# A change to a kernel

A Trainium2 kernel in raw Bass. Each change is traced through the code before it is run; then its result is given, and at the end why.

## The inputs

From the reference program:

~~~python
D_MODEL = 1024
BATCH = 1
SEQ = 1024
DEPTH = 1
DEC_BATCH = 8
DEC_SEQ = 8
PAST_LEN = 8192
PAGE_SIZE = 128
N_BRANCH = 4
W_BR = D_MODEL // 2
POOL_WINDOWS = (2, 4, 8, 16)
N_POOL_GROUPS = 4
POOL_GW = W_BR // N_POOL_GROUPS
POOL_PREV = max(POOL_WINDOWS) - 1
SCONV_K = 3
CCONV_K = 31
CHUNK = 128
N_SGU_GROUPS = 4
SGU_GW = W_BR // N_SGU_GROUPS
N_MEM = 256
N_XHEADS = 4
XHEAD_DIM = D_MODEL // N_XHEADS
D_FF = 4 * D_MODEL
EPS = 1e-6
SPLIT_POINTS = (W_BR, 2 * W_BR, 3 * W_BR, 4 * W_BR, 6 * W_BR, 8 * W_BR)
PROJ_W = 8 * W_BR + N_BRANCH * D_MODEL
kernel_name = 'gated_parallel_pool_conv_sgu_conformer_decoder_step'
~~~

The reference program's inputs, by name, type and shape:

~~~text
x_prompt: float32 [1, 1024, 1024]
x_sample: float32 [8, 8, 1024]
state_pool: float32 [1, 8, 15, 512]
state_sconv: float32 [1, 8, 2, 512]
state_cconv: float32 [1, 8, 30, 512]
cache_mem_k: float32 [1, 8, 256, 4, 256]
cache_mem_v: float32 [1, 8, 256, 4, 256]
mem_prompt: float32 [1, 256, 1024]
norm_mix_g: float32 [1, 1024]
w_in: float32 [1, 1024, 8192]
pool_w: float32 [1, 4, 128, 128]
pool_scale: float32 [1, 512]
sconv_w: float32 [1, 3, 512]
sgu_ln_g: float32 [1, 512]
sgu_ln_b: float32 [1, 512]
sgu_w: float32 [1, 4, 128, 128]
sgu_b: float32 [1, 4, 128]
cconv_w: float32 [1, 31, 512]
cconv_b: float32 [1, 512]
cconv_ln_g: float32 [1, 512]
cconv_ln_b: float32 [1, 512]
w_branch: float32 [1, 4, 512, 1024]
b_gate: float32 [1, 4, 1024]
w_mix_out: float32 [1, 1024, 1024]
norm_x_g: float32 [1, 1024]
norm_mem_g: float32 [1, 1024]
w_xq: float32 [1, 1024, 1024]
w_xk: float32 [1, 1024, 1024]
w_xv: float32 [1, 1024, 1024]
w_xo: float32 [1, 1024, 1024]
norm_ffn_g: float32 [1, 1024]
w_ff1: float32 [1, 1024, 4096]
w_ff2: float32 [1, 4096, 1024]
norm_f_g: float32 [1024]
~~~

## The kernel

This version passes the check below. Parts that the changes do not touch are left out, as marked.

~~~python
import itertools
from contextlib import ExitStack
import concourse.bass as bass
from concourse import mybir
F32 = mybir.dt.float32
F32R = mybir.dt.float32r
ALU = mybir.AluOpType
ACT = mybir.ActivationFunctionType
AX_X = mybir.AxisListType.X
P = 128
D_MODEL = 1024
SEQ = 1024
DEC_B, DEC_L = 8, 8
N_SAMPLE = DEC_B * DEC_L
T = SEQ + N_SAMPLE
W_BR = 512
KT = D_MODEL // P
# ... lines 18 to 32 left out
TILE = T * 4
REGION = KT * TILE
# ... lines 35 to 75 left out
HT = T // 2
HC = HT // 2
HALVES = [slice(0, HT), slice(HT, T)]
# ... lines 79 to 125 left out
    last, table = {b: None for b in range(4)}, {}
    used = {b: b - 4 for b in range(4)}
    for n in range(7 * U1 + T2):
        at = divmod(n, 7) if n < 7 * U1 else n - 7 * U1
        count = 3 if n < 7 else 4 if n < 7 * U1 + T2 - PAIRS else 2
        b = min(range(count), key=lambda b: used[b])
        table[at] = (b, last[b])
        last[b], used[b] = at, n
    return table
BANKS = bank_pairs()
ATTEND = {min(4 * G + 6 + 2 * dt, 34 + dt): (G, dt) for G in range(8) for dt in range(2)}
K_BANKS = [6, 7, 4, 5]
Z_LANES = 3
TAPS_D = {3: 7, 4: 6, 5: 7, 6: 6, 7: 5, 12: 3, 14: 6, 16: 5, 18: 6, 21: 4}
TAPS_CU = [(1, 8), (1, 9), (1, 9), (1, 9)]
TAPS_A = [6, 6, 5, 3]
TAPS_B = [4, 6]
assert sum(TAPS_D.values()) + sum(sum(t) for t in TAPS_CU) + sum(TAPS_A + TAPS_B) == CT * CCONV_K
class Chain:
    def __init__(self, eng, sem):
        self.eng, self.sem, self.n = eng, sem, 0
    def link(self, ins):
        self.n += 1
        ins.then_inc(self.sem, 1)
        self.eng.wait_ge(self.sem, self.n)
def build(nc, a, o, scratch):
    ctx = ExitStack()
    with ctx:
        _build(nc, a, o, scratch, ctx)
def _build(nc, a, o, scratch, ctx):
    base = nc.sbuf_base + (-nc.sbuf_base) % 32
    def at(name, shape, offset, dt=F32):
        return nc.alloc_sbuf_tensor_at(name, shape, dt, offset=base + offset)
    def S(name):
        return ctx.enter_context(nc.semaphore(name))
    Q = [REGION * i for i in range(5)]
    R1 = Q[2]
    o_w = 5 * REGION
    o_t = o_w + 6 * 4096
    o_c = o_t + 3 * TILE
    w_raw = at("w_raw", [P, 2, 1024], o_w)
    w_hi = at("w_hi", [P, 2, 1024], o_w + 8192, F32R)
    w_lo = at("w_lo", [P, 2, 1024], o_w + 16384, F32R)
    tmp = [at(f"tmp{i}", [P, T], o_t + i * TILE) for i in range(3)]
    ident = at("ident", [P, P], o_c)
    vec_b = at("vec_b", [P, VB_N * 4], o_c + 512)
    ones = at("ones", [P, 1], o_c + 768)
    assert o_c + 800 <= nc.sbuf_usable_end - base
    h_hi = at("h_hi", [P, KT, T], Q[0], F32R)
    h_lo = at("h_lo", [P, KT, T], Q[1], F32R)
    x_res = at("x_res", [P, KT, T], Q[0])
    xs_hi = at("xs_hi", [P, KT, T], Q[1], F32R)
    xs_lo = at("xs_lo", [P, KT, T], Q[2], F32R)
    area = {p: Q[1] + i * 4 * 2 * HT * 4 for p, i in {1: 0, 6: 1, 5: 2, 2: 4, 7: 5, 3: 6, 4: 7}.items()}
    opnd = {p: at(f"opnd{p}", [P, PAIRS, 2, HT], area[p], F32R) for p in ORDER}
    o_s = Q[1] + 3 * 4 * 2 * HT * 4
    slot_at = {1: o_s, 6: o_s + 4096, 5: o_s + 8192, 2: o_s + 12288,
               7: o_w + 16384, 3: o_w + 12288, 4: o_w + 20480}
    slot = {p: at(f"slot{p}", [P, 2, PAIRS, P], slot_at[p], F32R) for p in ORDER}
    opnd_f = {p: at(f"opnd_f{p}", [P, PAIRS, 2, HT], area[p]) for p in ORDER}
    slot_f = {p: at(f"slot_f{p}", [P, 2, PAIRS, P], slot_at[p]) for p in ORDER}
    raw1 = {b: at(f"raw1_{b}", [P, PAIRS, P], o_w + 2048 * i) for i, b in enumerate(("A11", "A12", "A21", "A22"))}
    raw2_at = {"A11": [o_w + 4096 * q for q in range(4)], "A12": [o_w + 16384] + [o_t + 4096 * q for q in range(3)],
# ... lines 189 to 195 stand in the diff
    br_hi = [at(f"br_hi{i}", [P, CT, T], Q[3 - i], F32R) for i in range(2)]
    br_lo = [at(f"br_lo{i}", [P, CT, T], Q[3 - i] + CT * TILE, F32R) for i in range(2)]
    mv_hi = at("mv_hi", [P, KT, T], Q[3], F32R)
    mv_lo = at("mv_lo", [P, KT, T], Q[4], F32R)
    slots_d = at("slots_d", [P, 5, EXT_D], R1)
    xn = at("xn", [P, 2, 1024], R1)
    fbuf = at("fbuf", [P, 2, 1024], R1 + 8192)
    ws_raw = at("ws_raw", [P, HEADS, P], R1 + 16384)
    bd_raw = at("bd_raw", [N_SAMPLE, HEADS, N_SAMPLE], R1 + 18432)
    cc_raw = at("cc_raw", [120, 2, W_BR], R1 + 19456)
    pl_raw = at("pl_raw", [120, W_BR], R1 + 23552)
    oA = R1 + 27200
    xring = at("xring", [P, 4, 1024], oA)
    ext_a = at("ext_a", [P, 2, EXT_A], oA)
    sums = at("sums", [P, 2, EXT_A], oA + 9792)
    pooled = at("pooled", [P, T], oA + 19584)
    mem_hi = at("mem_hi", [P, KT, N_MEM], oA + 16384, F32R)
    mem_lo = at("mem_lo", [P, KT, N_MEM], oA + 24576, F32R)
    kv_out = at("kv_out", [P, MT, W_BR], oA + 12288)
    tail_d = at("tail_d", [N_SAMPLE, 2, W_BR], oA + 8192)
    tail_a = at("tail_a", [N_SAMPLE, 2, W_BR], oA + 23936)
    tail_b = at("tail_b", [N_SAMPLE, 2, W_BR], oA)
    v_out = at("v_out", [N_SAMPLE, W_BR], oA)
    oV = R1 + 59968
    v_tok = at("v_tok", [P, 9, W_BR], oV)
    b_h = at("b_h", [P, T], Q[4])
    ext_b = at("ext_b", [P, EXT_B], Q[4] + TILE)
    oR = R1 + 78464
    vring = at("vring", [P, 2, T], oR)
    oring = at("oring", [P, 2, T], oR + 2 * TILE)
    prod = at("prod", [P, DEC_B, DEC_L, CCONV_K], oR + 2 * TILE)
    oK = oR + 4 * TILE
    ws_t = at("ws_t", [P, HEADS, P], oK)
    bd_t = at("bd_t", [N_SAMPLE, HEADS, N_SAMPLE], oK + 2048)
    st_pool = at("st_pool", [P, CT, 120], oK + 3072)
    st_sc = at("st_sc", [P, CT, 16], oK + 4992)
    vec_a = at("vec_a", [P, VA_N * 4], oK + 5248)
    pool_wt = at("pool_wt", [P, CT, P], oK + 5888)
    small = at("small", [P, 128], oK + 7936)
    assert oK + 8448 <= 5 * REGION
    sc_raw = at("sc_raw", [16, W_BR], o_t)
    vec_raw = at("vec_raw", [VA_N + VB_N, W_BR], o_t + 2048)
    ln_g = at("ln_g", [P, W_BR], o_t)
    ln_b = at("ln_b", [P, W_BR], o_t + 2048)
    bias_s = at("bias_s", [P, HEADS, P], o_t + TILE)
    tailbuf = at("tailbuf", [P, CT, CCONV_H + N_SAMPLE], o_t + TILE + 2048)
    ss = small[:, 0:11]
    bn = small[:, 16:70].rearrange("p (t s) -> p t s", t=9)
    bn_mv = small[:, 72:90].rearrange("p (t s) -> p t s", t=9)
    v_rstd = small[:, 91:100]
    inv_cnt = small[:, 104:119]
    kvring = at("kvring", [P, 4, MT * D_MODEL], Q[1])
    kt_hi = at("kt_hi", [P, KT, N_MEM], Q[1] + 32768, F32R)
    kt_lo = at("kt_lo", [P, KT, N_MEM], Q[1] + 40960, F32R)
    kt_s = at("kt_s", [P, 2, KT, N_MEM], Q[1] + 32768)
    v_hi = at("v_hi", [P, MT, D_MODEL], Q[1] + 49152, F32R)
    v_lo = at("v_lo", [P, MT, D_MODEL], Q[1] + 57344, F32R)
    ptm = at("ptm", [P, DEC_B, 2 * HEADS * N_SAMPLE], Q[1] + 49152)
    p_s = at("p_s", [N_SAMPLE, D_MODEL], Q[1] + 65536)
    pt_hi = [at(f"pt_hi{i}", [P, MT, 512], (o_t + TILE, Q[1])[i], F32R) for i in range(2)]
    pt_lo = [at(f"pt_lo{i}", [P, MT, 512], (o_t + 2 * TILE, Q[1] + 4096)[i], F32R) for i in range(2)]
    qm = [at(f"qm{i}", [P, KT * N_SAMPLE], o_t + TILE + (i // 2) * TILE + (i % 2) * 2048) for i in range(4)]
    probs = at("probs", [P, 4, N_MEM], o_t)
    sm = at("sm", [P, 60], o_t + 4096)
    y_t = [at("y_t0", [P, 4, D_MODEL], area[1]), at("y_t1", [P, 4, D_MODEL], area[5])]
    y_s = at("y_s", [P, D_MODEL], area[7])
    gf = at("gf", [P, D_MODEL], area[7] + 4096)
    junk = at("junk", [P, 2, D_MODEL], area[7] + 8192)
    fst = at("fst", [P, 3, 9], area[7] + 16384)
    def y_tile(t):
        return y_t[t // 4][:, t % 4, :] if t < 8 else y_s[:, :]
    PS = ctx.enter_context(nc.psum_tensor("PS", [P, 8, 512], F32))
    def pset(n):
        k = (n + (N_XO if n >= N_XO else 0)) % 2
        return PS[:, 3 * k:3 * k + 3, :]
    def accumulated(n, sems):
        return sems[n % 2], n // 2 + 1
    def product_of(u, p):
        b = 2 * BANKS[u, K_OF[p]][0]
        return PS[:, b:b + 2, 0:HC]
    def product2_of(t):
        b = 2 * BANKS[t][0]
        return PS[:, b:b + 2, 0:HC]
    def two(ap):
        return ap.rearrange("p (c n) -> p c n", c=2)
    def sums_tmp(j):
        return s_tmp[:, j, :, :]
    def w_source(p):
        if p in (1, 2, 4):
            return raw1[{1: "A11", 2: "A12", 4: "A22"}[p]][:, :, :]
        return {5: slot_f[5][:, 1, :, :], 6: slot_f[6][:, 1, :, :], 7: sums_tmp(0), 3: sums_tmp(1)}[p]
    def w2_block(block, q, h):
        return raw2[block][q][:, PAIRS * h:PAIRS * h + PAIRS, :]
    def held(i, j):
        return opnd[HELD2[(2 * i + j // 4) % 5]][:, j % 4, :, :]
    def held_pair(i, r, part):
        return opnd[HELD2[(2 * i + r // 2) % 5]][:, 2 * (r % 2):2 * (r % 2) + 2, part, :]
    def quarter(q, which):
        return x_res[:, 2 * q + (which > 20), HALVES[which % 10 - 1]]
# ... lines 295 to 301 stand in the diff
        return bulk_in[r], 16 * (len(range(r, 18, 4)) + i + 1)
    def late_source(p, j):
        if p in (2, 3):
            return xs_tile(2 * j + 1)[:, HALVES[p - 2]]
        return x_res[:, 2 * j, HALVES[1 if p == 7 else 0]]
    def flat(ap):
        return ap.rearrange("p a b -> p (a b)")
    def spans(ap):
        return [ap[:, 0:2 * CW].rearrange("p (c n) -> p c n", c=2), ap[:, 2 * CW:T]]
    def pspans(n):
        s = pset(n)
        return [s[:, 0:2, 0:CW], s[:, 2, 0:T - 2 * CW]]
    def pieces(ap):
        return [ap[:, 0:2 * CW].rearrange("p (c n) -> p c n", c=2), ap[:, 2 * CW:SEQ],
                ap[:, SEQ:T].rearrange("p (b l) -> p b l", b=DEC_B)]
    def ppieces(n):
        s = pset(n)
        return [s[:, 0:2, 0:CW], s[:, 2, 0:TAIL],
                s[:, 2, TAIL:TAIL + N_SAMPLE].rearrange("p (b l) -> p b l", b=DEC_B)]
    def epieces(ext, head):
        return [ext[:, head:head + 2 * CW].rearrange("p (c n) -> p c n", c=2), ext[:, head + 2 * CW:head + SEQ],
                eseq(ext, head, head)]
    def eseq(ext, head, first):
        s = ext[:, head + SEQ:head + SEQ + DEC_B * (head + DEC_L)].rearrange("p (b l) -> p b l", b=DEC_B)
        return s[:, :, first:first + DEC_L]
    def eseqs(ext, head, first, count):
        s = ext[:, head + SEQ:head + SEQ + DEC_B * (head + DEC_L)].rearrange("p (b l) -> p b l", b=DEC_B)
        return s[:, :, first:first + count]
    def eheads(ext, head):
        s = ext[:, head + SEQ:head + SEQ + DEC_B * (head + DEC_L)].rearrange("p (b l) -> p b l", b=DEC_B)
        return s[:, :, 0:head]
    def sample_sums(ct):
        return slots_d[:, ct + 1, CCONV_H + SEQ:CCONV_H + SEQ + N_SAMPLE]
    def va(row, ct):
        return vec_a[:, 4 * row + ct:4 * row + ct + 1]
    ready = [S("acc0_ready"), S("acc1_ready")]
    drained = [S("acc0_drained"), S("acc1_drained")]
    aux_ready, aux_drained = S("aux_ready"), S("aux_drained")
    w_in_dram = [S("w_raw0"), S("w_raw1")]
    w_hi_done, w_split, w_begun = S("w_hi_done"), S("w_split"), S("w_begun")
    sample_prod, sample_sum = S("sample_prod"), S("sample_sum")
    lane_hi, lane_split = S("lane_hi"), S("lane_split")
    def pooled_slabs(z):
        return z if z < Z_LANES else z - (S_GATE - Z_LANES)
    def split_done(z, half=1):
        if Z_LANES <= z < S_GATE:
            return lane_split, z - Z_LANES + 1
        return w_split, 2 * pooled_slabs(z) + half + 1
    act_step, dve_step, pool_step = S("act_step"), S("dve_step"), S("pool_step")
    ident_ready, ones_ready, zeros_ready = S("ident_ready"), S("ones_ready"), S("zeros_ready")
    x_in = [S(f"x_in{i}") for i in range(4)]
    setup_in, maps_in, vec_in, bd_in, ws_masked = (S("setup_in"), S("maps_in"), S("vec_in"), S("bd_in"),
                                                    S("ws_masked"))
    sq_done, var_done, std_done, xn_ready = S("sq_done"), S("var_done"), S("std_done"), S("xn_ready")
    hhi_done, hlo_done = S("hhi_done"), S("hlo_done")
    late_in = S("late_in")
    outs = [S("ring_out0"), S("ring_out1")]
    ring_full = S("ring_full")
    state_out = S("state_out")
    v_var, v_std, v_norm = S("v_var"), S("v_std"), S("v_norm")
    v_rows_ready = S("v_rows_ready")
    sgu_out, conv_done = S("sgu_out"), S("conv_done")
    tails_ready, pool_in_ready = S("tails_ready"), S("pool_in_ready")
# ... lines 365 to 385 left out
    x2_out = S("x2_out")
# ... lines 387 to 391 left out
    h_relu, h_sq = S("h_relu"), S("h_sq")
    h_t, h_op_hi, h_op_lo = S("h_t"), S("h_op_hi"), S("h_op_lo")
# ... lines 394 to 399 left out
    x2_dram, hid_dram = scratch["x2"], scratch["hid"]
# ... lines 401 to 425 left out
    def tile_psum(t):
        return flat(PS[:, 0:2, :]) if t < 9 and t % 2 == 0 else flat(PS[:, 6:8, :])
# ... lines 428 to 436 left out
    def _(sp):
# ... lines 438 to 528 left out
                name = "cache_mem_k" if n < 10 else "cache_mem_v"
                src = a[name][0, (n - 2) % 8].rearrange("m h d -> m (h d)")
            sp.dma_start(kvring[:, n % 4, :].rearrange("p (m d) -> p m d", m=MT),
                         src.rearrange("(m p) d -> p m d", p=P)).then_inc(bulk_in[n % 4], 16)
        sp.wait_ge(kv_stored, 8 * 16)
        for n in range(4):
            if n < 3:
                sp.wait_ge(moving_used, n + 1)
            else:
                sp.wait_ge(ready[(N_Q + 7) % 2], (N_Q + 7) // 2 + 1)
            kv_load(n)
        square(S_XO, w_sq["w_xo"], 0, 2)
        for n in (5, 4, *range(6, 18)):
            if n == 4:
                sp.wait_ge(pv_ready, 16)
            elif n == 5:
                sp.wait_ge(at_vl, 1)
            elif n < 14:
                sp.wait_ge(ks_t, n - 5)
            else:
                sp.wait_ge(so_ready, n - 13)
            kv_load(n)
        square(S_XO, w_sq["w_xo"], 2, 8)
        def raw_load(block, u):
            if u == 0:
                sp.wait_ge(*split_done(S_FF - 1))
            elif block == "A11":
                sp.wait_ge(w_op_lo, done(u - 1, 1))
                sp.wait_ge(w_sums, 4 * (u - 1) + SUM_OF[7])
            elif block == "A12":
                sp.wait_ge(w_op_lo, done(u - 1, 2))
                sp.wait_ge(w_sums, 4 * (u - 1) + SUM_OF[3])
            elif block == "A21":
                sp.wait_ge(w_sums, 4 * (u - 1) + SUM_OF[5])
            else:
                sp.wait_ge(w_sums, 4 * (u - 1) + SUM_OF[5])
                sp.wait_ge(w_op_lo, done(u - 1, 4))
            e, m = int(block in ("A12", "A22")), 2 * u + int(block in ("A21", "A22"))
            sp.dma_start(raw1[block][:, :, :], w_ff1[e][:, :, P * m:P * m + P]).then_inc(raw_in[block], 16)
        def block_load(block, c, q):
            if c == 1:
                k = {"A21": 3, "A22": 5, "A12": 6}.get(block)
                if k is None:
                    sp.wait_ge(w_sums, summed(6, q, 1))
                else:
                    sp.wait_ge(w_op_lo, half_done(x_of(k, q, 1)))
            elif block == "A11":
                sp.wait_ge(w_op_lo, 7 * U1)
                if q == 3:
                    sp.wait_ge(wino, done(U1 - 1, 3))
            elif block == "A12":
                if q == 0:
                    sp.wait_ge(wino, done(U1 - 1, 7))
                else:
                    sp.wait_ge(h_sq, 4 * U1)
                    sp.wait_ge(h_t, 4 * U1)
            else:
                sp.wait_ge(wino, done(U1 - 1, 3 if block == "A21" else 4))
            if c > 0 or q > 0:
                sp.wait_ge(raw_in[block], blocks_in(block, c, q) - 16)
            e, m = int(block in ("A12", "A22")), 2 * q + int(block in ("A21", "A22"))
            sp.dma_start(raw2[block][q][:, :, :], w_ff2[c, e][:, :, P * m:P * m + P]).then_inc(raw_in[block], 16)
# ... lines 591 to 597 stand in the diff
            p = ORDER2[k]
            sp.wait_ge(wino, held_free(2 * i + r // 2))
            for u in range(2):
                sp.wait_ge(*unit_stored(8 * c + 2 * r + u))
            if i > 0:
                sp.wait_ge(*operand_in(i - 1, r))
            u0 = 8 * c + 2 * r
            sp.dma_start(held_pair(i, r, 1).bitcast(F32),
                         hid_dram[u0:u0 + 2, :, HT * (p - 1):HT * p].rearrange("u p n -> p u n")).then_inc(
                             operand_in(i, r)[0], 16)
        def residual_load(i):
            sp.dma_start(x_res[:, i, :], x2_dram[i]).then_inc(xres_in[i // 2], 16)
        for u in range(U1):
            for block in ("A11", "A12", "A21", "A22"):
                raw_load(block, u)
            if u >= 2:
                unit_store(u - 2)
        block_load("A11", 0, 0)
        for r in range(4):
            operand_load(0, r)
            if r == 1:
                block_load("A11", 0, 1)
        unit_store(U1 - 2)
        block_load("A11", 0, 2)
        for r in range(4):
# ... lines 623 to 629 stand in the diff
        block_load("A12", 0, 1)
        unit_store(U1 - 1)
        block_load("A12", 0, 2)
# ... lines 633 to 639 stand in the diff
        block_load("A21", 0, 1)
        for i in range(1, I2):
            if i + 1 < I2:
                operand_load(i + 1, 2)
                operand_load(i + 1, 3)
            if i == 1:
                block_load("A21", 0, 2)
                block_load("A21", 0, 3)
            if i + 2 < I2:
                operand_load(i + 2, 0)
                operand_load(i + 2, 1)
            for q in range(4):
                if i == 1:
                    block_load("A22", 0, q)
                elif i == 3:
                    block_load("A21", 1, q)
                elif i == 5:
                    block_load("A11", 1, q)
                    block_load("A22", 1, q)
                elif i == 6:
                    block_load("A12", 1, q)
            if i == I2 - 2:
                sp.dma_start(gf[:, :], a["norm_f_g"].unsqueeze(0).broadcast_to([P, D_MODEL])).then_inc(gf_in, 16)
        for n_y, t in enumerate(itertools.chain(*Y_GROUPS)):
            t0, tw = TOK_TILES[t]
            sp.wait_ge(y_ready, n_y + 1)
            dst = o["y_prompt"][0][t0:t0 + tw, :] if t < 8 else o["y_sample"].rearrange("b l d -> (b l) d")
            sp.dma_start(dst, y_tile(t)[0:tw, :]).then_inc(y_out[t % 4], 16)
        for j in range(4):
            sp.wait_ge(y_out[j], 16 * len(range(j, 9, 4)))
    @block.gpsimd
    def _(pool):
        chain = Chain(pool, pool_step)
        pool.wait_ge(ones_ready, 1)
        chain.link(nc.gpsimd.memset(ident[:, :], 0.0))
        nc.gpsimd.affine_select(out=ident[:, :], in_=ident[:, :], compare_op=ALU.not_equal, fill=1.0, base=0,
                                pattern=[[-1, P]], channel_multiplier=1).then_inc(ident_ready, 1)
        chain.link(nc.gpsimd.memset(bd_raw[:, :, :], 0.0))
        pool.wait_ge(pool_step, 2)
        for b in range(DEC_B):
            pool.dma_start(bd_raw[8 * b:8 * b + 8, :, 8 * b:8 * b + 8],
                           a["sgu_w"][0, :, 0:8, 0:8].rearrange("g t s -> t g s"),
                           allow_slow_non_contiguous=True).then_inc(bd_in, 16)
        def split(z, i=None):
            pool.wait_ge(w_in_dram[z % 2], 16 * (z // 2 + 1) if i is None else i * 16 + 16 * (z // 2 + 1))
            if i is not None:
                pool.wait_ge(w_begun, i * 2 + z)
            for half in range(2):
                cols = slice(512 * half, 512 * half + 512)
                nc.gpsimd.tensor_tensor(w_hi[:, z % 2, cols], w_raw[:, z % 2, cols],
                                        ones[:, 0:1].broadcast_to([P, 512]), ALU.mult).then_inc(w_hi_done, 1)
                count = 2 * pooled_slabs(z) + half + 1
                pool.wait_ge(w_hi_done, count if i is None else i * 4 + count)
                nc.gpsimd.tensor_tensor(w_lo[:, z % 2, cols], w_raw[:, z % 2, cols],
                                        w_hi[:, z % 2, cols].bitcast(F32), ALU.subtract).then_inc(w_split, 1)
        split(0)
        pool.wait_ge(bd_in, 16 * DEC_B)
        pool.wait_ge(setup_in, SETUP)
        nc.gpsimd.affine_select(out=ws_raw[:, :, :], in_=ws_raw[:, :, :], compare_op=ALU.is_ge, fill=0.0, base=0,
                                pattern=[[0, HEADS], [-1, P]], channel_multiplier=1).then_inc(ws_masked, 1)
        nc.gpsimd.affine_select(out=bd_raw[:, :, :], in_=bd_raw[:, :, :], compare_op=ALU.is_ge, fill=0.0, base=0,
                                pattern=[[0, HEADS], [-1, N_SAMPLE]], channel_multiplier=1).then_inc(ws_masked, 1)
# ... lines 702 to 731 left out
        nc.gpsimd.tensor_tensor(flat(v_hi[:, :, :]), kvring[:, 1, :], ones[:, 0:1].broadcast_to([P, MT * D_MODEL]),
                                ALU.mult).then_inc(at_vh, 1)
        pool.wait_ge(at_vh, 1)
        nc.gpsimd.tensor_tensor(flat(v_lo[:, :, :]), kvring[:, 1, :], flat(v_hi[:, :, :]).bitcast(F32),
# ... lines 736 to 798 left out
    def _(pe):
# ... lines 800 to 895 left out
        def x_transposed(t):
# ... lines 897 to 901 left out
            for kt in range(KT):
                mm = tr(flat(PS[:, 6:8, :])[:, kt * h:kt * h + h], xring[0:h, n % 4, kt * P:(kt + 1) * P],
                        ident[0:h, 0:h])
            mm.then_inc(aux_ready, 1)
        def v_prompt(g):
# ... lines 907 to 909 left out
            for t in range(8):
                mm = tr(flat(PS[:, 6:8, :])[:, t * P:(t + 1) * P], vring[:, g % 2, t * P:(t + 1) * P], ident[:, :])
# ... lines 912 to 1002 left out
        for g in range(HEADS):
# ... lines 1004 to 1010 left out
            acc = flat(pset(n))
# ... lines 1012 to 1255 left out
    def _(act):
# ... lines 1257 to 1304 left out
        for s_ in range(9 + 3):
# ... lines 1306 to 1320 left out
            if s_ == 6:
                act.wait_ge(aux_ready, AUX["ws"] + 1)
                copy(flat(ws_t[:, :, :]), PS[:, 2, :])
                copy(flat(bd_t[:, :, :]), PS[0:N_SAMPLE, 5, 0:HEADS * N_SAMPLE]).then_inc(aux_drained, 1)
            if s_ == 8:
                act.wait_ge(aux_ready, AUX["pl"] + 1)
                copy(flat(st_pool[:, :, :]), PS[:, 2, 0:CT * 120])
                copy(flat(st_sc[:, :, :]), PS[:, 5, 0:CT * 16]).then_inc(aux_drained, 1)
# ... lines 1329 to 1342 left out
        def x_out(t):
# ... lines 1344 to 1346 left out
            copy(oring[:, t % 2, 0:KT * tw], flat(PS[:, 6:8, :])[:, 0:KT * tw]).then_inc(aux_drained, 1)
# ... lines 1348 to 1350 left out
        def v_rows(g):
            act.wait_ge(aux_ready, AUX[f"v{g}a"] + 1)
            copy(v_tok[:, 0:8, g * P:(g + 1) * P],
                 flat(PS[:, 6:8, :]).rearrange("p (t c) -> p t c", t=8)).then_inc(aux_drained, 1)
# ... lines 1355 to 1359 left out
        def store_rows(aux_name, stage, head, new, out_prompt, out_sample):
            act.wait_ge(aux_ready, AUX[aux_name] + 1)
            copy(stage[:, 0, :], PS[0:N_SAMPLE, 6, :])
            copy(stage[0:head, 1, :], PS[0:head, 7, :]).then_inc(aux_drained, 1)
            act.wait_ge(aux_drained, AUX[aux_name] + 1)
            act.dma_start(out_prompt[0, 0], stage[0:head, 1, :]).then_inc(state_out, 16)
            for b in range(DEC_B):
                act.dma_start(out_sample[0, b][out_sample.shape[2] - new:, :],
                              stage[DEC_L * (b + 1) - new:DEC_L * (b + 1), 0, :]).then_inc(state_out, 16)
        def kv_rows(which, g):
# ... lines 1370 to 1374 left out
            copy(flat(kv_out[:, :, :]), flat(PS[:, 6:8, :])).then_inc(aux_drained, 1)
# ... lines 1376 to 1469 left out
        def stage_hi(u, i=None):
# ... lines 1471 to 1474 left out
            else:
                act.wait_ge(stage_in, i * 32 + 16 * (u + 1))
                copy(flat(br_hi[q % 2][:, bass.ds(i * 2 + ct, 1), :]), stage_of(q)).then_inc(br_hi_done, 1)
# ... lines 1478 to 1513 left out
        for q, k in enumerate(BRANCHES):
            with act.Fori(0, 2) as i:
                for mm_ in range(4):
# ... lines 1517 to 1532 left out
                    if q == 3 and j == 1:
                        for jj in range(2):
                            mj = mm_ - 1 + jj
                            act.wait_ge(gated, i * 4 + (8 * q + mj + 2))
                            copy(flat(mv_hi[:, bass.ds(i * 4 + mj, 1), :]),
                                 flat(merged[:, bass.ds(i * 4 + mj, 1), :])).then_inc(mv_hi_done, 1)
        def residual_tiles(n0):
            ph = 0
            with act.Fori(0, 4) as i:
                for j in range(2):
# ... lines 1543 to 1545 left out
                    nc.scalar.activation(tmp[2][:, :], flat(x_res[:, bass.ds(i * 2 + j, 1), :]),
                                         ACT.Square).then_inc(res_sq, 1)
                    act.wait_ge(scaled, i * 2 + (8 * ph + j + 1))
                    copy(flat(xs_hi[:, bass.ds(i * 2 + j, 1), :]), tmp[1][:, :]).then_inc(xs_hi_done, 1)
# ... lines 1550 to 1554 left out
        def query_hi(m, n, i=None):
            act.wait_ge(drained[n % 2], n // 2 + 1 if i is None else i + (n // 2 + 1))
            dst = mv_hi[:, m, :] if i is None else flat(mv_hi[:, bass.ds(i * 2 + m, 1), :])
# ... lines 1558 to 1564 left out
        for g in range(4):
            act.wait_ge(at_t, g + 1)
            copy(flat(kt_hi[:, 2 * g:2 * g + 2, :]), PS[:, K_BANKS[g], :]).then_inc(at_kh, 1)
# ... lines 1568 to 1595 left out
        for b in range(DEC_B):
# ... lines 1597 to 1599 left out
            copy(flat(kt_s[:, b % 2, 0:4, :]), flat(PS[:, 0:2, :])).then_inc(ks_a, 1)
# ... lines 1601 to 1616 left out
            if p in (4, 7):
                act.wait_ge(x_t, 4 * j + (3 if p == 7 else 4))
            copy(opnd[p][:, j, 0, :], late_source(p, j)).then_inc(late_hi, 1)
        def weight_hi(u, p):
            if u >= 1:
                act.wait_ge(wino, slot_free(u, p))
            elif p == 7:
                act.wait_ge(w_begun, S_FF)
            elif p in (3, 4):
                n = N_XO + 7
                act.wait_ge(ready[n % 2], n // 2 + 1)
            if p in (1, 2, 4):
                block = {1: "A11", 2: "A12", 4: "A22"}[p]
                act.wait_ge(raw_in[block], raws_in(block, u))
            else:
                act.wait_ge(w_sums, 4 * u + SUM_OF[p])
            copy(slot[p][:, 0, :, :], w_source(p)).then_inc(w_op_hi, 1)
        def weight2_hi(x):
            (i, q), h = divmod(x // 2, PAIRS), x % 2
            block = BLOCK2[ORDER2[i % 7]]
            act.wait_ge(wino, slot_given(x))
            if i % 7 in SUMS2:
                act.wait_ge(w_sums, summed(i, q, h))
            else:
                act.wait_ge(raw_in[block], blocks_in(block, i // 7, q))
            copy(slot[RING2[x % 5]][:, 0, :, :], w2_block(block, q, h)).then_inc(w_op_hi, 1)
        for m in range(KT):
            n, j = N_XO + m, m // 2
            if m == KT - 2:
                weight_hi(0, 1)
            act.wait_ge(drained[n % 2], n // 2 + 1)
            act.dma_start(x2_dram[m], x_res[:, m, :]).then_inc(x2_out, 16)
            if m == KT - 1:
                act.wait_ge(x_t, 4 * j + 2)
                copy(opnd[6][:, j, 0, :], opnd_f[6][:, j, 1, :]).then_inc(xs_hi_done, 1)
            act.wait_ge(sumsq, 10 + m)
            nc.scalar.activation(tmp[2][:, :], x_res[:, m, :], ACT.Square).then_inc(res_sq, 1)
            if m == KT - 2:
                weight_hi(0, 6)
                weight_hi(0, 2)
            if m % 2 == 0:
                act.wait_ge(scaled, KT + m + 1)
                copy(opnd[1][:, j, 0, :], xs_tile(m)[:, HALVES[0]]).then_inc(xs_hi_done, 1)
                act.wait_ge(x_t, 4 * j + 1)
                copy(opnd[5][:, j, 0, :], opnd_f[5][:, j, 1, :]).then_inc(xs_hi_done, 1)
            elif m < KT - 1:
                act.wait_ge(x_t, 4 * j + 2)
                copy(opnd[6][:, j, 0, :], opnd_f[6][:, j, 1, :]).then_inc(xs_hi_done, 1)
            if m == KT - 2:
                weight_hi(0, 7)
                for i in range(N_LATE_EARLY):
                    late_operand_hi(i)
                weight_hi(0, 5)
        def p1_copied(u):
            act.wait_ge(wino, done(u, 1))
            if u == 0:
                act.wait_ge(sumsq, 10 + KT)
            else:
                act.wait_ge(s1_used, u)
            copy(two(s1), product_of(u, 1)).then_inc(s1_ready, 1)
        def hidden_squared(u, block):
            src, p, count = {"h11": (u4, 1, 4 * u + 1), "h22": (hidden(u, 3), 3, 4 * u + 2),
                             "h12": (hidden(u, 5), 5, 4 * u + 3), "h21": (u3, 2, 4 * u + 4)}[block]
# ... lines 1680 to 1685 stand in the diff
        def operand_hi(i, r):
            act.wait_ge(*operand_in(i, r))
            copy(held_pair(i, r, 0), held_pair(i, r, 1).bitcast(F32)).then_inc(h_op_hi, 1)
        for i in range(N_LATE_EARLY, N_LATE_EARLY + 3):
            late_operand_hi(i)
        p1_copied(0)
        for i in range(N_LATE_EARLY + 3, N_LATE_EARLY + 6):
            late_operand_hi(i)
        weight_hi(0, 3)
        weight_hi(0, 4)
        for i in range(N_LATE_EARLY + 6, len(LATE)):
            late_operand_hi(i)
        act.wait_ge(r_var, 2)
        nc.scalar.activation(tmp[0][:, :], tmp[0][:, :], ACT.Sqrt).then_inc(r_std, 1)
        for u in range(U1 - 1):
            if u >= 1:
                weight_hi(u, 3)
                hidden_squared(u - 1, "h21")
                weight_hi(u, 4)
                p1_copied(u)
            weight_hi(u + 1, 1)
            weight_hi(u + 1, 6)
            hidden_squared(u, "h11")
            weight_hi(u + 1, 2)
            weight_hi(u + 1, 7)
            hidden_squared(u, "h22")
            weight_hi(u + 1, 5)
            hidden_squared(u, "h12")
        u = U1 - 1
        weight_hi(u, 3)
        hidden_squared(u - 1, "h21")
        weight_hi(u, 4)
        p1_copied(u)
        weight2_hi(0)
        weight2_hi(1)
        hidden_squared(u, "h11")
        operand_hi(0, 0)
        operand_hi(0, 1)
        hidden_squared(u, "h22")
        operand_hi(0, 2)
        weight2_hi(2)
        operand_hi(0, 3)
        hidden_squared(u, "h12")
        weight2_hi(3)
        hidden_squared(u, "h21")
        weight2_hi(4)
        def y_squares(part, tiles, cols):
            for t in tiles:
                tw, k = TOK_TILES[t][1], squares[0]
                squares[0] += 1
                if k >= 2:
                    act.wait_ge(fs_sq, k - 1)
                nc.scalar.activation(junk[0:tw, k % 2, cols], y_tile(t)[0:tw, cols], ACT.Square,
                                     accum_out=fst[0:tw, part, t:t + 1]).then_inc(fs_sq, 1)
        squares = [0]
        def first_rows_out(t):
            b = 4 + 2 * (t % 2)
            act.wait_ge(aux_ready, AUX[f"yt{t}"] + 1)
            copy(y_tile(t)[:, :], flat(PS[:, b:b + 2, :])).then_inc(aux_drained, 1)
            act.wait_ge(aux_drained, AUX[f"yt{t}"] + 1)
            if t == 0:
                act.wait_ge(fst_ready, 1)
            y_squares(0, [t], slice(0, D_MODEL))
# ... lines 1749 to 1786 left out
    def _(dve):
# ... lines 1788 to 1884 left out
        for ct in range(CT):
# ... lines 1886 to 1908 left out
            if ct == 0:
# ... lines 1910 to 1912 left out
                v.tensor_tensor(flat(bias_s[:, :, :]), PS[:, 6, :], flat(bias_s[:, :, :]),
# ... lines 1914 to 1936 left out
        for g in range(HEADS):
# ... lines 1938 to 1946 left out
            acc, dst = flat(pset(n)), oring[:, k % 2, :]
# ... lines 1948 to 1993 left out
        def stage_lo(u, i=None):
# ... lines 1995 to 1998 left out
            else:
                dve.wait_ge(br_hi_done, i * 2 + (u + 1))
                hi = flat(br_hi[q % 2][:, bass.ds(i * 2 + ct, 1), :])
                lo = flat(br_lo[q % 2][:, bass.ds(i * 2 + ct, 1), :])
# ... lines 2003 to 2084 left out
        for q in range(4):
            with dve.Fori(0, 2) as i:
                for mm_ in range(4):
# ... lines 2088 to 2097 left out
                    m_t = flat(merged[:, bass.ds(i * 4 + mm_, 1), :])
# ... lines 2099 to 2104 left out
                    if q == 3:
                        dve.wait_ge(mv_hi_done, i * 4 + (mm_ + 1))
                        v.tensor_tensor(flat(mv_lo[:, bass.ds(i * 4 + mm_, 1), :]), m_t,
                                        flat(mv_hi[:, bass.ds(i * 4 + mm_, 1), :]).bitcast(F32),
                                        ALU.subtract).then_inc(mv_lo_done, 1)
        def residual_tiles(n0, row):
# ... lines 2111 to 2113 left out
            with dve.Fori(0, 4) as i:
                for j in range(2):
# ... lines 2116 to 2118 left out
                    x_f = flat(x_t)
# ... lines 2120 to 2130 left out
                    v.tensor_tensor(flat(xs_lo[:, bass.ds(i * 2 + j, 1), :]), tmp[1][:, :],
                                    flat(xs_hi[:, bass.ds(i * 2 + j, 1), :]).bitcast(F32),
                                    ALU.subtract).then_inc(xs_lo_done, 1)
        def inverse_rms(ph, n):
            dve.wait_ge(aux_ready, AUX[f"sum{ph}"] + 1)
            v.tensor_scalar(tmp[0][:, 0:SEQ], flat(PS[:, 6:8, :]), 1.0 / D_MODEL, EPS, ALU.mult,
# ... lines 2137 to 2157 left out
        def query(m, n, count, i=None):
# ... lines 2159 to 2166 left out
            hi = mv_hi[:, m, :] if i is None else flat(mv_hi[:, bass.ds(i * 2 + m, 1), :])
            lo = mv_lo[:, m, :] if i is None else flat(mv_lo[:, bass.ds(i * 2 + m, 1), :])
# ... lines 2169 to 2174 left out
        for g in range(4):
            dve.wait_ge(at_kh, g + 1)
            v.tensor_tensor(flat(kt_lo[:, 2 * g:2 * g + 2, :]), PS[:, K_BANKS[g], :],
                            flat(kt_hi[:, 2 * g:2 * g + 2, :]).bitcast(F32), ALU.subtract).then_inc(at_kl, 1)
# ... lines 2179 to 2217 left out
        for b in range(DEC_B):
# ... lines 2219 to 2221 left out
            v.tensor_copy(flat(kt_s[:, b % 2, 4:8, :]), flat(PS[:, 2:4, :])).then_inc(ks_d, 1)
# ... lines 2223 to 2256 left out
        for m in range(KT):
            n, j = N_XO + m, m // 2
            wait_ready(n)
            x_f, xs = x_res[:, m, :], xs_tile(m)
            gain = vec_b[:, 4 * VB_FFN + m:4 * VB_FFN + m + 1]
            for s, d in zip(pspans(n), spans(x_f)):
                ins = v.tensor_tensor(d, s, d, ALU.add)
            ins.then_inc(drained[n % 2], 1)
            dve.wait_ge(drained[n % 2], n // 2 + 1)
            def squares_summed():
                dve.wait_ge(res_sq, KT + m + 1)
                v.tensor_tensor(tmp[0][:, :], tmp[0][:, :], tmp[2][:, :], ALU.add).then_inc(sumsq, 1)
                dve.wait_ge(sumsq, 11 + m)
            if m < KT - 1:
                squares_summed()
                dve.wait_ge(x2_out, 16 * (m + 1))
            v.tensor_scalar(xs, x_f, gain, None, ALU.mult).then_inc(scaled, 1)
            dve.wait_ge(scaled, KT + m + 1)
            t1, t2 = opnd_f[5][:, j, 1, :], opnd_f[6][:, j, 1, :]
            if m % 2 == 0:
                v.tensor_tensor(t1, xs[:, HALVES[1]], xs[:, HALVES[0]], ALU.subtract).then_inc(x_t, 1)
                x_operand_lo(1, j)
            else:
                even = x_res[:, m - 1, :]
                v.tensor_tensor(t2, xs[:, HALVES[1]], t1, ALU.subtract).then_inc(x_t, 1)
                v.tensor_tensor(even[:, HALVES[1]], even[:, HALVES[1]], xs[:, HALVES[1]], ALU.subtract).then_inc(x_t, 1)
                dve.wait_ge(x_t, 4 * j + 3)
                v.tensor_tensor(even[:, HALVES[0]], t2, xs[:, HALVES[0]], ALU.subtract).then_inc(x_t, 1)
                dve.wait_ge(x_t, 4 * j + 4)
                x_operand_lo(5, j)
                x_operand_lo(6, j)
            if m == KT - 1:
                squares_summed()
            if m == KT - 2:
                for i in range(3):
                    late_operand_lo(i)
        def p6_added(u):
            dve.wait_ge(wino, done(u, 6))
            dve.wait_ge(s1_ready, u + 1)
            v.tensor_tensor(two(u2), product_of(u, 6), two(s1), ALU.add).then_inc(taken, 1)
        def p7_added(u):
            dve.wait_ge(wino, done(u, 7))
            if u >= 1:
                dve.wait_ge(h_sq, 4 * u)
            dve.wait_ge(taken, 6 * u + 1)
            v.tensor_tensor(two(u3), product_of(u, 7), two(u2), ALU.add).then_inc(taken, 1)
            dve.wait_ge(taken, 6 * u + 3)
        def scaled_relu(dst, half):
            r = tmp[0][:, HALVES[half]]
            v.scalar_tensor_tensor(out=dst, in0=dst, scalar=0.0, in1=r, op0=ALU.max, op1=ALU.mult).then_inc(h_relu, 1)
        def hidden_11_added(u):
            dve.wait_ge(wino, done(u, 2))
            if u == 0:
                dve.wait_ge(late_lo, LATE.index((3, 3)) + 1)
            if u >= 1:
                dve.wait_ge(h_sq, 4 * u - 3)
            v.tensor_tensor(two(u4), product_of(u, 2), two(s1), ALU.add).then_inc(taken, 1)
            dve.wait_ge(taken, 6 * u + 2)
            dve.sem_inc(s1_used, 1)
        def hidden_11(u):
            hidden_11_added(u)
            scaled_relu(u4, 0)
        def hidden_22_added(u):
# ... lines 2320 to 2325 stand in the diff
        def hidden_22(u):
            hidden_22_added(u)
            scaled_relu(hidden(u, 3), 1)
        def hidden_12(u):
            h12 = two(hidden(u, 5))
            dve.wait_ge(wino, done(u, 3))
            v.tensor_tensor(h12, product_of(u, 3), h12, ALU.add).then_inc(taken, 1)
            dve.wait_ge(taken, 6 * u + 5)
            scaled_relu(hidden(u, 5), 1)
        def hidden_21(u):
            dve.wait_ge(wino, done(u, 4))
            v.tensor_tensor(two(u3), two(u3), product_of(u, 4), ALU.subtract).then_inc(taken, 1)
            dve.wait_ge(taken, 6 * u + 6)
            scaled_relu(u3, 0)
        def hidden_sums(u):
            h11, h12, h21, h22 = (hidden(u, p) for p in (1, 5, 2, 3))
            dve.wait_ge(h_sq, 4 * u + 3)
            v.tensor_tensor(hidden(u, 7), h12, h22, ALU.subtract).then_inc(h_t, 1)
            dve.wait_ge(h_t, 4 * u + 1)
            v.tensor_tensor(hidden(u, 5), h12, h11, ALU.subtract).then_inc(h_t, 1)
            dve.wait_ge(h_t, 4 * u + 2)
            v.tensor_tensor(hidden(u, 6), h22, hidden(u, 5), ALU.subtract).then_inc(h_t, 1)
            dve.wait_ge(h_t, 4 * u + 3)
            dve.wait_ge(h_sq, 4 * u + 4)
            v.tensor_tensor(hidden(u, 4), hidden(u, 6), h21, ALU.subtract).then_inc(h_t, 1)
        def weight_sum(u, p):
            a11, a12, a21, a22 = (raw1[b][:, :, :] for b in ("A11", "A12", "A21", "A22"))
            if p == 7:
                for block in ("A11", "A21"):
                    dve.wait_ge(raw_in[block], raws_in(block, u))
                dve.wait_ge(w_sums, 4 * u)
                dve.wait_ge(w_op_lo, done(u - 1, 7))
                ins = v.tensor_tensor(sums_tmp(0), a21, a11, ALU.subtract)
            elif p == 6:
                dve.wait_ge(wino, slot_free(u, 6))
                dve.wait_ge(raw_in["A22"], raws_in("A22", u))
                dve.wait_ge(w_sums, 4 * u + SUM_OF[7])
                ins = v.tensor_tensor(w_source(6), sums_tmp(0), a22, ALU.add)
            elif p == 3:
                dve.wait_ge(raw_in["A12"], raws_in("A12", u))
                dve.wait_ge(w_sums, 4 * u + SUM_OF[6])
                dve.wait_ge(w_op_lo, done(u - 1, 3))
                ins = v.tensor_tensor(sums_tmp(1), a12, w_source(6), ALU.subtract)
            else:
                dve.wait_ge(wino, slot_free(u, 5))
                ins = v.tensor_tensor(w_source(5), a21, a22, ALU.add)
            ins.then_inc(w_sums, 1)
        def weight2_sum(i, q, h):
            c, k = divmod(i, 7)
            a11, a12, a21, a22 = (w2_block(b, q, h) for b in ("A11", "A12", "A21", "A22"))
            if k == 2:
                dve.wait_ge(w_op_lo, half_done(x_of(7 * c, q, h)))
                dve.wait_ge(raw_in["A21"], blocks_in("A21", c, q))
                ins = v.tensor_tensor(a11, a21, a11, ALU.subtract)
            elif k == 3:
                dve.wait_ge(raw_in["A22"], blocks_in("A22", c, q))
                dve.wait_ge(w_sums, summed(7 * c + 2, q, h))
                ins = v.tensor_tensor(a21, a21, a22, ALU.add)
            elif k == 4:
                dve.wait_ge(w_op_lo, half_done(x_of(7 * c + 2, q, h)))
                dve.wait_ge(w_sums, summed(7 * c + 2, q, h))
                ins = v.tensor_tensor(a11, a11, a22, ALU.add)
            else:
# ... lines 2389 to 2506 left out
def kernel(**inputs):
# ... lines 2508 to 2518 left out
    scratch = {
# ... lines 2520 to 2522 left out
        "x2": nc.dram_tensor("x2_scratch", (KT, P, T), F32).ap(),
        "hid": nc.dram_tensor("hid_scratch", (U1, P, 7 * HT), F32).ap(),
# ... lines 2525 to 2528 left out
~~~

## The check

Each version is built for the chip and then run in the instruction-level simulator with its race detector on. The run must end, and the outputs must be finite and agree with the reference within bounds. A version can fail by a data race, a semaphore race, a deadlock, NaN or inf, wrong values, a read of memory that it has not written, or a refusal by the build. The simulator fills memory that was never written with NaN and refuses most reads of bytes that still belong to an earlier tile.

## Change 1, to the kernel above

~~~diff
--- before.py
+++ after.py
@@ -189,7 +189,7 @@
                "A21": [area[3] + 4096 * q for q in range(4)], "A22": [area[4] + 4096 * q for q in range(4)]}
     raw2 = {b: [at(f"raw2_{b}_{q}", [P, 2 * PAIRS, P], raw2_at[b][q]) for q in range(PAIRS)] for b in raw2_at}
     s_tmp = at("s_tmp", [P, 2, PAIRS, P], o_w + 8192)
-    stage = at("stage", [P, 2, 7, HT], Q[0])
+    stage = [at(f"stage{i}", [P, 7, HT], Q[0] + i * (REGION - 7 * HT * 4)) for i in range(2)]
     s1, u2 = tmp[2][:, HALVES[0]], tmp[2][:, HALVES[1]]
     u3, u4 = tmp[1][:, HALVES[0]], tmp[1][:, HALVES[1]]
     merged = at("merged", [P, KT, T], Q[4])
@@ -295,7 +295,7 @@
     def xs_tile(m):
         return x_res[:, m, :] if m < KT - 1 else tmp[1][:, :]
     def hidden(u, p):
-        return stage[:, u % 2, p - 1, :]
+        return stage[u % 2][:, p - 1, :]
     def unit_stored(u):
         return stage_out[u % 2], 16 * (u // 2 + 1)
     def operand_in(i, r):
@@ -591,7 +591,7 @@
         def unit_store(u):
             sp.wait_ge(h_sq, 4 * u + 4)
             sp.wait_ge(h_t, 4 * u + 4)
-            sp.dma_start(hid_dram[u], stage[:, u % 2, :, :].rearrange("p a n -> p (a n)")).then_inc(
+            sp.dma_start(hid_dram[u], flat(stage[u % 2][:, :, :])).then_inc(
                 stage_out[u % 2], 16)
         def operand_load(i, r):
             c, k = divmod(i, 7)
@@ -623,7 +623,7 @@
             operand_load(1, r)
         sp.wait_ge(x2_out, 16 * KT)
         sp.wait_ge(*unit_stored(U1 - 2))
-        for i in range(3):
+        for i in range(4):
             residual_load(i)
         block_load("A11", 0, 3)
         block_load("A12", 0, 0)
@@ -633,7 +633,7 @@
         block_load("A21", 0, 0)
         block_load("A12", 0, 3)
         sp.wait_ge(*unit_stored(U1 - 1))
-        for i in range(3, KT):
+        for i in range(4, KT):
             residual_load(i)
         operand_load(2, 0)
         operand_load(2, 1)
@@ -1680,6 +1680,7 @@
             act.wait_ge(h_relu, count)
             if u < 2:
                 act.wait_ge(late_lo, len(LATE))
+                act.wait_ge(x2_out, 16 * KT)
             else:
                 act.wait_ge(*unit_stored(u - 2))
             nc.scalar.activation(hidden(u, p), src, ACT.Square).then_inc(h_sq, 1)
@@ -2320,6 +2321,8 @@
             dve.wait_ge(wino, done(u, 5))
             if u >= 2:
                 dve.wait_ge(*unit_stored(u - 2))
+            else:
+                dve.wait_ge(x2_out, 16 * KT)
             v.tensor_tensor(two(hidden(u, 3)), product_of(u, 5), two(u3), ALU.add)
             v.tensor_tensor(two(hidden(u, 5)), product_of(u, 5), two(u2), ALU.add).then_inc(taken, 1)
             dve.wait_ge(taken, 6 * u + 4)
~~~

### Trace

**Step 1. The hunks in order.**
- Allocation: one `stage` of [P, 2, 7, HT] at Q[0] becomes two tensors `stage0` and `stage1`, the second at Q[0] + (REGION - 7·HT·4).
- `hidden(u, p)` indexes the list, then p-1.
- `unit_store` takes `flat(stage[u % 2][:, :, :])` as its source.
- SP, first residual batch: range(3) becomes range(4). Buffers x_res 0..3, semaphores xres_in[0], xres_in[1].
- SP, second batch: range(3, KT) becomes range(4, KT).
- ACT `hidden_squared`, u < 2: adds a wait for x2_out at 16·KT = 128.
- DVE `hidden_22_added`, u < 2: adds the same wait.

**Step 2. Bytes of the new placement.** T = 1088, TILE = 4352, REGION = 34816, HT·4 = 2176, and one stage is 7·2176 = 15232. `stage0` covers 0..15232 of Q[0]. `stage1` starts at 34816 - 15232 = 19584 and ends at 34816, exactly where Q[1] begins, so it does not enter `opnd[1]` at Q[1]. 19584 is 612·32, so alignment holds. The old pair covered 0..30464, which is tiles 0..6 of x_res. Tile 7 (30464..34816) was outside it and is now inside `stage1`. The gap 15232..19584 belongs to no stage.

**Step 3. Shapes.** `hidden` returned [P, HT] before and still does, so `two(...)` gives [P, 2, 272] to match `product_of`. `flat` on [P, 7, 544] gives [P, 3808], and `hid_dram[u]` is [P, 7·HT] = [P, 3808]. The order p, then n is kept, so `operand_load` still finds product p at HT·(p-1). The printed uses of the outer name `stage` are all converted; `store_rows` has a parameter of that name, which is local. Whether a left-out line names the outer one cannot be seen.

**Step 4. Does unit 1 overwrite tile 7 before it is saved?** Slots of unit 1: p=1 at 19584 (tile 4, second half), p=2 at 21760 (tile 5, first), p=3 at 23936 (tile 5, second), p=4 at 26112 (tile 6, first), p=5 at 28288 (tile 6, second), p=6 at 30464 and p=7 at 32640 (both halves of tile 7). Tile 7 is read by `act.dma_start(x2_dram[m], x_res[:, m, :])` at m=7. DVE waits `x2_out, 16 * (m + 1)` only under `if m < KT - 1`, so formerly nothing on DVE waited for the eighth store. The writers of tile 7 are `hidden(u, 7)` and `hidden(u, 6)` in `hidden_sums`, on DVE. `hidden_sums(1)` waits `h_sq >= 7`. The third square of unit 1, h12, is on ACT, and ACT waited x2_out ≥ 128 before it. The full count of eight transfers is 128, and the Trainium skill's DMA page says that only the full increment means that the data has landed; here all eight have given theirs. The store is therefore finished, whatever the DVE order.

**Step 5. Other readers of tile 7.** ACT's `Square` of x_res[:, 7, :] gives res_sq 16, and DVE waits `res_sq, KT + m + 1` = 16 in `squares_summed`. DVE's own scaling read goes into `xs_tile(7)` = tmp[1] and is followed by `dve.wait_ge(scaled, 16)`. Its residual add into tile 7 is followed by a wait on `drained`. `late_source` with j=3 and p in (2, 3) takes `xs_tile(7)`, which is tmp[1] and not x_res. No printed reader of tile 7 stays open.

**Step 6. Do the shifted slots of unit 1 hit late operand reads?** `hidden_22_added(1)` now writes tile 5 second half (source of late p=3, j=2) and tile 6 second half (p=7, j=3). Before, it wrote tile 4 and tile 5 second halves, so of these only the tile 6 read is a different one. It needs u3, which `p7_added(1)` makes after `dve.wait_ge(h_sq, 4 * u)` = 4. All four squares of unit 0 follow ACT's `late_lo, len(LATE)` wait. Each late low part needs its high part, and ACT also issued every `late_operand_hi` copy before its unit loop. ACT is strict FIFO, and the later semaphore covers the earlier engine reads. All late reads have ended. ACT's squares of unit 1 have the same late_lo wait directly. Tile 4 second half and tile 5 first half, slots 1 and 2, are written by those squares only.

**Step 7. Unit 0.** `stage0` is at the old bytes. Slots 3 and 5 are tile 1 first half and tile 2 first half, as before; DVE had already waited for the stores of tiles 0..6. The added waits only strengthen this. Units 2 and up wait `unit_stored(u - 2)`, whose store took h_sq and h_t at 4·(u-2) + 4: the parity buffer alone matters, and parity has not changed.

**Step 8. Is residual tile 3 loaded too early?** With c in 0..1, r in 0..3 and two units each, U1 = 16. The first batch waits `unit_stored(14)`: stage_out[0] ≥ 128. Tile 3 is 13056..17408. The part below 15232 is slot 7 of `stage0`, stored by unit 14 and not used by unit 15. The rest lies in the gap, ending 2176 bytes before `stage1`. Under the old layout that rest held `stage[1]` slot 1, which is why three tiles were the limit. Unit 15 may still be computing: its squares, sums and store touch 19584 and above. No overlap.

**Step 9. Second batch.** Tile 4 is 17408..21760 and enters `stage1`; it follows `unit_stored(15)`. Tiles 5, 6 and 7 are also behind that. The DRAM source x2_dram is behind `sp.wait_ge(x2_out, 16 * KT)`. Each tile is loaded once: 0..3, then 4..7.

**Step 10. Semaphore counts.** xres_in[1] gets 16 from tile 2 and 16 from tile 3, together 32 from these two as before; the two are now in flight together. A wait for both loads is unaffected; a wait for only one of the two would be ambiguous. The waiters are left out. The pairing by `i // 2` and `quarter`, which uses tiles 2q and 2q+1, are consistent with a wait for both.

**Step 11. Can the new waits hang?** ACT issues all eight x2 stores in the `for m in range(KT)` loop, before its first `hidden_squared`. Those stores depend on `drained` from DVE's own earlier m loop, not on anything after `hidden_22_added(0)`. x2_out is never cleared in the printed lines. On SP, no wait is moved ahead of the work that feeds it: the residual load of tile 3 adds no wait. No cycle arises.

**Step 12. Weighing.** The riskiest new access is the write of `hidden(1, 6)` and `hidden(1, 7)` over x_res tile 7, while its last store could be in flight. It is closed by `act.wait_ge(x2_out, 16 * KT)` in front of the squares that `hidden_sums` waits for, and again by DVE's own new wait. The early load of tile 3 is closed by the gap below 19584. What remains is the unseen xres_in waiters and any unseen use of `stage`. The forecast is that the version passes.

Verdict before the run: it passes the check (chance of passing: 91 in 100).

### Result

The version passed the check. It also gave the right result on a Trainium2 chip.

## Why change 1 passed

A near version failed with a data race:

~~~text
RaceCondition: Single-core race (core 0)
WRITE(stage1_113) without proper synchronization with prior op READ(x_res_60) that updates x2_out to 128, but this WRITE only waited on x2_out >= 112. The prior op is SDMA packets on HWDGE queue of Activation (qActDynamicHW) engines 0,1,2,3,4,5,6,7,8,9,10,11,12,13,14,15 (#101 on engine 0).
Prior Instruction I-16570 : ACT DMACopy wait:S[acc0_drained]>=70 out=[dt.float32@x2_scratch_set+974848:[[1088, 128], [1, 1088]]] in=[dt.float32@x_res_60_set+7616:[[8704, 128], [1, 1088]]] queue=qActDynamicHW mode=Copy oob_is_err=True cce_op=AluOpType.bypass single_packet=False ant_dge_precooked=True  update:S[x2_out]+=16
[cut]
~~~

From that version to this one:

~~~diff
--- before.py
+++ after.py
@@ -1681,4 +1681,5 @@
             if u < 2:
                 act.wait_ge(late_lo, len(LATE))
+                act.wait_ge(x2_out, 16 * KT)
             else:
                 act.wait_ge(*unit_stored(u - 2))
@@ -2321,4 +2322,6 @@
             if u >= 2:
                 dve.wait_ge(*unit_stored(u - 2))
+            else:
+                dve.wait_ge(x2_out, 16 * KT)
             v.tensor_tensor(two(hidden(u, 3)), product_of(u, 5), two(u3), ALU.add)
             v.tensor_tensor(two(hidden(u, 5)), product_of(u, 5), two(u2), ALU.add).then_inc(taken, 1)
~~~

The place most easily broken is tile 7 of `x_res`, bytes 30464..34816 of Q[0]. The old `stage` ended at 30464. `stage1` now runs 19584..34816, so its slots 6 and 7 lie on that tile, which is read asynchronously by the eighth `act.dma_start(x2_dram[m], x_res[:, m, :])`. Without the added waits, DVE waits for x2 stores only under `if m < KT - 1`, so it stops at 16·7 = 112.

The near version's message names this: a WRITE of `stage1_113` against the store's READ at `x_res_60_set+7616`, and 7616 = 7·1088 is tile 7. It had waited for `x2_out >= 112` where 128 is needed. The message, as far as it is shown, does not name the writing instruction. Likely it is `hidden(u, 7)` of unit 1 in `hidden_sums`, the first printed write onto tile 7.

The lines that differ are the two `wait_ge(x2_out, 16 * KT)`. DVE meets its own in `hidden_22_added(0)`, long before `hidden_sums(1)`. ACT's stands before the squares for which `hidden_sums` waits with `h_sq, 4 * u + 3`. Either path covers the write by the code; each wait alone was not run.

The rule is from the Trainium skill's DMA page: only the full increment shows that the data has landed. Eight stores make 128. The message applies the same threshold.

The trace in hindsight. Step 4 decided it: it placed slots 6 and 7 of `stage1` on tile 7, saw that DVE's old waits left out the eighth store, and closed the gap with 128. The near version's message names that same read and 112. Step 8's clearance also recounts: tile 3 ends at 17408 and `stage1` starts at 19584, 2176 bytes later.

Steps 3 and 10 left open unseen uses of `stage` and the unseen `xres_in` waiters. The pass settles that the check finds no fault in either.

To carry over. When a staging buffer is moved over a tile that an asynchronous DMA still reads, list every tile newly covered and check that each writer is ordered behind the full completion count of the last store, not the count for the tiles covered before.
